# A change to a kernel

A Trainium2 kernel in raw Bass. Each change is traced through the code before it is run; then its result is given, and at the end why.

## The inputs

From the reference program:

~~~python
D_MODEL = 1024
BATCH = 1
SEQ = 512
DEPTH = 2
HEAD_DIM = 64
D_MIX = D_MODEL
D_FF = 2816
PLE_DIM = 256
ROPE_THETA = 10000.0
LN_EPS = 1e-5
RMS_EPS = 1e-6
NEG_INF = -1e30
LOG_FLOOR = 1e-30
ATTN_QBLK = 128
NSA_WIDTH = D_MIX // 4
NSA_HEADS = NSA_WIDTH // HEAD_DIM
NSA_KV = 1
CMP_LEN = 32
CMP_STRIDE = 16
CMP_HID = 256
SEL_BLOCK = 64
SEL_TOPN = 16
SEL_FORCE = 1e4
NSA_WINDOW = 512
NSA_QBLK = SEL_BLOCK
SWA_WIDTH = D_MIX // 4
SWA_HEADS = SWA_WIDTH // HEAD_DIM
SWA_KV = 2
SWA_WINDOW = 128
HGRN_WIDTH = D_MIX // 2
HGRN_HEADS = 4
HGRN_DIM = HGRN_WIDTH // HGRN_HEADS
HGRN_CHUNK = 64
N_IN = (NSA_WIDTH + 6 * NSA_KV * HEAD_DIM + 3 * NSA_HEADS
        + SWA_WIDTH + 2 * SWA_KV * HEAD_DIM + 4 * HGRN_WIDTH)
kernel_name = 'hybrid_nsa_swa_hgrn2_macaron_deepnorm'
_drawn_inputs = setup_inputs
def setup_inputs(seed: int = 0) -> dict:
    key = jax.random.key(seed)
    ks = jax.random.split(key, 20)
    f32 = jnp.float32
    beta = (8.0 * DEPTH) ** -0.25
    def nrm(k, shape, scale):
        return jax.random.normal(k, shape, f32) * scale
    return {
        'x': nrm(ks[0], (BATCH, SEQ, D_MODEL), 1.0),
        'p': nrm(ks[1], (DEPTH, BATCH, SEQ, PLE_DIM), 1.0),
        'ln_g': 1.0 + nrm(ks[2], (DEPTH, 3, D_MODEL), 0.02),
        'ln_b': nrm(ks[3], (DEPTH, 3, D_MODEL), 0.02),
        'ffn_w_gu': nrm(ks[4], (DEPTH, 2, D_MODEL, 2 * D_FF), D_MODEL ** -0.5),
        'ffn_w_down': nrm(ks[5], (DEPTH, 2, D_FF, D_MODEL), beta * D_FF ** -0.5),
        'w_in': nrm(ks[6], (DEPTH, D_MODEL, N_IN), D_MODEL ** -0.5),
        'w_out': nrm(ks[7], (DEPTH, D_MIX, D_MODEL), beta * D_MIX ** -0.5),
        'cmp_pos': nrm(ks[8], (DEPTH, CMP_LEN, HEAD_DIM), 0.1),
        'cmp_k_w1': nrm(ks[9], (DEPTH, CMP_LEN * HEAD_DIM, CMP_HID), (CMP_LEN * HEAD_DIM) ** -0.5),
        'cmp_k_w2': nrm(ks[10], (DEPTH, CMP_HID, HEAD_DIM), CMP_HID ** -0.5),
        'cmp_v_w1': nrm(ks[11], (DEPTH, CMP_LEN * HEAD_DIM, CMP_HID), (CMP_LEN * HEAD_DIM) ** -0.5),
        'cmp_v_w2': nrm(ks[12], (DEPTH, CMP_HID, HEAD_DIM), CMP_HID ** -0.5),
        'swa_sinks': nrm(ks[13], (DEPTH, SWA_HEADS), 0.5),
        'hgrn_lb_raw': nrm(ks[14], (DEPTH, HGRN_WIDTH), 0.1),
        'hgrn_norm_g': 1.0 + nrm(ks[15], (DEPTH, HGRN_WIDTH), 0.02),
        'ple_w': nrm(ks[16], (DEPTH, PLE_DIM, D_MODEL), beta * PLE_DIM ** -0.5),
        'ple_gate_w': nrm(ks[17], (DEPTH, D_MODEL, D_MODEL), D_MODEL ** -0.5),
        'ple_gate_b': nrm(ks[18], (DEPTH, D_MODEL), 0.02),
    }
def setup_inputs(seed=0):
    import zlib
    import numpy as np
    out = dict(_drawn_inputs(seed))
    spreads = {}
    factors = {'cmp_pos': 7.947,
     'cmp_k_w1': 4.628,
     'cmp_k_w2': 4.836,
     'swa_sinks': 8.0,
     'hgrn_lb_raw': 4.548,
     'hgrn_norm_g': 8.0,
     'ple_gate_b': 8.0}
    for name, (base, spread) in spreads.items():
        noise = np.random.default_rng([zlib.crc32(name.encode()), seed]).standard_normal(out[name].shape)
        drawn = base * np.exp(spread * noise) if base else spread * noise
        out[name] = __import__('jax').numpy.asarray(drawn.astype(out[name].dtype))
    for name, factor in factors.items():
        out[name] = (out[name] * factor).astype(out[name].dtype)
    return out
~~~

## The kernel

This version passes the check below. Parts that the changes do not touch are left out, as marked.

~~~python
from contextlib import ExitStack
import numpy as np
import concourse.bass as bass
from concourse import mybir
F32 = mybir.dt.float32
F32R = mybir.dt.float32r
ALU = mybir.AluOpType
ACT = mybir.ActivationFunctionType
AX = mybir.AxisListType
P = 128
D_MODEL, SEQ, DEPTH, D_FF, PLE_DIM = 1024, 512, 2, 2816, 256
HEAD_DIM, NSA_HEADS, SWA_HEADS, HGRN_HEADS = 64, 4, 4, 4
CMP_LEN, CMP_STRIDE, CMP_HID = 32, 16, 256
N_CMP = (SEQ - CMP_LEN) // CMP_STRIDE + 1
DT = D_MODEL // P
FT = D_FF // P
QT = SEQ // P
# ... lines 18 to 28 left out
T_Q, T_CMP, T_SLC, T_WIN, T_GATE, T_SQ, T_SK, T_SV, T_HQ, T_HF, T_HI, T_HG = 0, 2, 3, 4, 5, 6, 8, 9, 10, 14, 18, 22
C_ID, C_ROT, C_DUP, C_ROTDUP, C_BAND, C_CAUSAL, C_CMP = (P * k for k in range(7))
C_MASK = C_BAND
NC = 32
C_HG = C_CMP + QT * NC
# ... lines 34 to 46 left out
        for half in (0, 64):
# ... lines 48 to 59 left out
        same = (s // (2 * m)) == (t // (2 * m))
# ... lines 61 to 66 left out
def build(nc, x, p, ln_g, ln_b, ffn_w_gu, ffn_w_down, w_in, w_out, cmp_pos, cmp_k_w1, cmp_k_w2, cmp_v_w1,
          cmp_v_w2, swa_sinks, hgrn_lb_raw, hgrn_norm_g, ple_w, ple_gate_w, ple_gate_b, consts_d, rope_d, out):
    with ExitStack() as whole:
        def place(at, name, shape, dt=F32):
            tile = nc.alloc_sbuf_tensor_at(name, shape, dt, offset=at[0])
            at[0] += 4 * int(np.prod(shape[1:]))
            at[0] += -at[0] % 32
            assert at[0] <= SBUF_END
            return tile
        ps = whole.enter_context(nc.psum_tensor("banks", [P, 8, 512], F32))
        low = [SBUF_BEGIN]
        ident = place(low, "ident", [P, P])
        mean_w = place(low, "mean_w", [P, P])
        mask_r = place(low, "mask_r", [P, C_HG - C_MASK], F32R)
        ident_r = place(low, "ident_r", [P, P], F32R)
# ... lines 82 to 97 left out
        SIZE = {"y_raw": (2, 4, 2), "y_ok": DT, "m0_mm": 1, "squared": DT, "sq_used": DT - 1, "acc": DT - 2,
                "mean_mm": 1, "sq_mm": 1, "d2_out": 1, "v_out": 1, "r_out": 1, "scaled": DT, "affine": DT, "x_hi": DT, "x_lo": DT,
                "gate_done": FT, "h_done": FT, "h_hi": FT, "h_lo": FT,
                "p_in": 16 * QT, "p_turned": PT_, "p_hi": PT_, "p_lo": PT_, "e_act": DT, "e_done": DT,
                "misc_in": 16 * 4, "aux_in": 16 * 3, "rope_in": 16 * 2, "made": 4, "out_act": 13, "out_dve": 13,
                "a0": 4, "d0": 4, "a1": 4, "d1": 4, "d2": 4, "p2": 4, "a2": 4, "d3": 4, "c_mm": 16, "att_done": 16,
                "b4_mm": 17, "b4_out": 17, "st_mm": 12, "st_out": 12, "pv_done": 16, "o_raw": 4, "sq_done": 4, "ms_mm": 4,
# ... lines 105 to 114 stand in the diff
            sems[name] = nc.alloc_semaphore(name)
        raw_in = [nc.alloc_semaphore(f"raw_in{k}") for k in range(RAW)]
        def upto(name, i, n):
            size = SIZE[name]
            if isinstance(size, int):
                return sems[name], size * i + n
            return sems[name], (i // len(size)) * sum(size) + sum(size[:i % len(size)]) + n
        steps = {"dve": 0, "act": 0}
        def then(eng, which, ins):
            ins.then_inc(sems[f"{which}_step"], 1)
            steps[which] += 1
            eng.wait_ge(sems[f"{which}_step"], steps[which])
        def piece_of(w, layer, k0, kt, c0, n=P):
            return w[layer].rearrange("(t p) n -> p t n", p=P)[:, k0:k0 + kt, c0:c0 + n]
        stream, split_at, first_of, cmp_at = [], [], {}, {}
        def add(src, kt, n=P, split=True, cmp=None):
            if split:
                split_at.append(len(stream))
            stream.append((src, kt, n, len(split_at) - 1 if split else None, cmp))
        DOWN = ((0, 8), (8, 8), (16, 6))
        for layer in range(DEPTH):
# ... lines 136 to 172 left out
        def load_piece(sp, c):
            src, kt, n, _n, _cmp = stream[c]
            if c >= RAW:
# ... lines 176 to 178 left out
                else:
                    sp.wait_ge(sems["cmp_mm"], cmp + 1)
            sp.dma_start(raw_view(c), src).then_inc(raw_in[c % RAW], 16)
# ... lines 182 to 185 left out
        def split_hi(act, n):
# ... lines 187 to 192 left out
            act.activation(part_view(whi, n), raw_view(c).rearrange("p k n -> p (k n)"), ACT.Copy).then_inc(sems["hi_done"], 1)
# ... lines 194 to 205 left out
        def multiply(pe, n, bank, hi, lo, first=True, last=True, ks=None, ready=None, finish=True):
            kt = stream[split_at[n]][1]
            ks = range(kt) if ks is None else ks
            pe.wait_ge(sems["lo_done"], n + 1)
            slot = n % SPLIT
            for i, k in enumerate(ks):
                if ready:
                    ready(k)
                mm = three(pe, ps[:, bank, :], whi[:, slot, k, :], wlo[:, slot, k, :], hi(k), lo(k),
                           first and i == 0, last and i == len(ks) - 1)
            if finish:
                mm.then_inc(sems["mm_done"], 1)
        def multiply_first(pe, n, banks, version):
            for u in range(3):
                pe.wait_ge(sems["lo_done"], n + u + 1)
            for k in range(DT + 1):
# ... lines 222 to 227 left out
                if k:
                    pe.wait_ge(*upto("x_lo", version, k))
                    for u in range(3):
                        slot = (n + u) % SPLIT
                        mm = pe.matmul(ps[:, banks[u], :], whi[:, slot, k - 1, :], xlo[:, k - 1, :], start=False, stop=(k == DT))
                        if k == DT:
                            mm.then_inc(sems["mm_done"], 1)
# ... lines 235 to 243 left out
        def m0_pe(pe, i, tiles):
            for j in range(tiles):
                pe.wait_ge(*upto("y_raw", i, j + 1))
                mm = pe.matmul(ps[:, 6, :], mean_w[:], xT[:, j, :], start=(j == 0), stop=(j == tiles - 1))
            mm.then_inc(sems["m0_mm"], 1)
        def norm_act(act, i, version, between):
# ... lines 250 to 254 left out
            act.activation(shift[:], shift[:], ACT.Exp, scale=-0.5).then_inc(sems["r_out"], 1)
            for j in range(DT):
# ... lines 257 to 259 left out
                act.activation(xhi[:, j, :], xT[:, j, :], ACT.Identity, bias=b, scale=g).then_inc(sems["x_hi"], 1)
                act.activation(xT[:, j, :], xT[:, j, :], ACT.Identity, bias=b, scale=g).then_inc(sems["affine"], 1)
# ... lines 262 to 309 left out
        def ffn_pe(pe, layer, half):
# ... lines 311 to 317 left out
            for j in range(DT):
                for part, (k0, kt) in enumerate(DOWN):
# ... lines 320 to 329 left out
                    if (j, part) == (3, 0) and half:
                        pe.wait_ge(*upto("p_in", layer, 16 * QT))
                        for k in range(PT_):
                            for t in range(QT):
                                mm = pe.transpose(ps[:, 2 + k, t * P:(t + 1) * P], pin[:, t, k * P:(k + 1) * P], ident[:])
# ... lines 335 to 454 left out
        E_BANK, G_BANK = (0, 1, 2, 6, 7, 0, 4, 5), (3, 4, 5, 1, 2, 3, 6, 7)
        def embed_pe(pe, layer, at_, tiles):
# ... lines 457 to 461 left out
            for j in tiles:
# ... lines 463 to 465 left out
                for k in range(PT_):
                    mm = three(pe, ps[:, E_BANK[j], :], hi[:, k, m * P:(m + 1) * P], lo[:, k, m * P:(m + 1) * P],
                               phi[:, k, :], plo[:, k, :], k == 0, k == PT_ - 1)
            if tiles[-1] == whole_[-1]:
                mm.then_inc(sems["mm_done"], 1)
        def turn_out(pe, layer, tiles):
            for j in tiles:
                pe.wait_ge(*upto("e_done", layer, max(j + 1, 6)))
                if j >= 4:
                    pe.wait_ge(*upto("emptied", 1, j - 3))
                for t in range(QT):
                    mm = pe.transpose(ps[:, j % 4, t * P:(t + 1) * P], xT[:, j, t * P:(t + 1) * P], ident[:])
                mm.then_inc(sems["turned"], 1)
# ... lines 479 to 497 left out
        def ple_act(act, layer):
# ... lines 499 to 506 left out
            def x_high(j):
                act.wait_ge(sems["mm_done"], n0 + 11)
                act.wait_ge(*upto("e_done", layer, max(j + 1, 6)))
                act.activation(xhi[:, j, :], xT[:, j, :], ACT.Copy).then_inc(sems["x_hi"], 1)
# ... lines 511 to 565 left out
        at_m = [low[0]]
        proj = place(at_m, "proj", [P, 22, SEQ])
        lev = place(at_m, "lev", [P, 2 * LEVELS, SEQ])
        hmask = place(at_m, "hmask", [P, (LEVELS + 1) * P])
        rotm = place(at_m, "rotm", [P, 3 * P])
        reset = place(at_m, "reset", [P, SEQ])
        lsp = place(at_m, "lsp", [P, SEQ])
        lsg = place(at_m, "lsg", [P, SEQ])
        karg = place(at_m, "karg", [P, SEQ])
        logf = place(at_m, "logf", [P, SEQ])
        cum = place(at_m, "cum", [P, SEQ])
        qkd = place(at_m, "qkd", [P, 4, SEQ])
        v_tok = place(at_m, "v_tok", [P, 2, QT, P])
        att = place(at_m, "att", [P, 2, P])
        kd_t = place(at_m, "kd_t", [P, P])
        state = place(at_m, "state", [P, 2, P])
        dec = place(at_m, "dec", [P, 2, QT])
# ... lines 583 to 591 stand in the diff
        anyv = place(at_m, "anyv", [P, 1])
        mx = place(at_m, "mx", [P, 2, 2])
        nb = place(at_m, "nb", [P, 2, 2])
        sums = place(at_m, "sums", [P, 2, 2])
        rec = place(at_m, "rec", [P, 2, 2])
        e_sink = place(at_m, "e_sink", [P, 2, 2])
        assert at_m[0] <= STAGE_END
        var, rms, pos2 = xsum, shift, kd_t[0:CMP_LEN, :]
        cos, sin, sin_part = lsp, lsg, (karg, logf)
        prob = lev[:, 4:8, :].rearrange("p (a b) n -> p a b n", b=2)
        prob_t = lev[:, 8:14, :].rearrange("p (a b) n -> p a b n", b=2)
# ... lines 603 to 609 stand in the diff
                ("q", T_Q, 0, T_HQ), ("q", T_Q + 1, 0, T_HQ + 1), ("k", T_SLC, 0, T_HF), ("k", T_WIN, 0, T_HF + 1))
        QS_DONE = (1, 2, 2, 2, 3, 4, 4, 4)
        BLK = (T_HQ + 3, T_HF + 3)
# ... lines 613 to 619 left out
        def chunk_tile(s):
            return lev[:, ORDER[s] - T_HG, :] if ORDER[s] >= T_HG else proj[:, ORDER[s], :]
        def level(h, lv):
            return lev[:, LEVELS * (h % 2) + lv, :]
        def qd_of(h):
            return qkd[:, h % 2, :]
        def kd_of(h):
            return qkd[:, 2 + h % 2, :]
        def pairs(t, lv, side):
            return t.rearrange("p (b s m) -> p s b m", s=2, m=1 << lv)[:, side]
        def last_of(t, lv):
            m = 1 << lv
            v = t.rearrange("p (b s m) -> p s b m", s=2, m=m)[:, 0, :, m - 1:m]
            return v.broadcast_to([P, SEQ // (2 * m), m])
        def tokens(c):
            return slice(c * P, (c + 1) * P)
        def half(hh):
            return slice(64 * hh, 64 * hh + 64)
# ... lines 638 to 647 left out
        def in_pe(pe, layer):
            i, version, n0 = mix_of(layer)
            def values_turned(h):
# ... lines 651 to 653 left out
                for c in range(QT):
                    mm = pe.transpose(ps[:, 4, tokens(c)], proj[:, T_HI + h, tokens(c)], ident[:])
                mm.then_inc(sems["b4_mm"], 1)
            def products(n):
# ... lines 658 to 670 left out
                if c < QT - 1:
                    pe.wait_ge(*upto("b4_out", layer, b4_k(h, c)))
                    pe.transpose(ps[:, 4, 0:P], kd_of(h)[:, tok], ident[:]).then_inc(sems["b4_mm"], 1)
                elif h + 1 < H:
                    values_turned(h + 1)
                else:
                    pe.wait_ge(*upto("b4_out", layer, 4 * H))
                    for u, t in enumerate((T_SLC, T_WIN)):
                        projected(pe, layer, t)
                        for c in range(QT):
                            mm = pe.transpose(ps[:, 4, 256 * u + 64 * c:256 * u + 64 * c + 64], proj[64:128, t, tokens(c)],
                                              ident[64:128, 64:128])
                    mm.then_inc(sems["b4_mm"], 1)
            def outputs(n):
# ... lines 685 to 696 left out
                pe.matmul(ps[:, 6, tok], v_tok[:, h % 2, c, :], att[:, n % 2, :], start=(c == 0), stop=True).then_inc(sems["pv_done"], 1)
            def rotate(rs):
# ... lines 699 to 705 left out
                for m, first in ((2, 0), (1, 1)):
                    for r in rs:
                        kind, src, row, _dst = ROPE[r]
                        bank = 2 + 2 * (r % 2) + first
                        if kind == "k":
                            mm = pe.matmul(ps[:, bank, :], rotm[row:row + 64, m * P:(m + 1) * P], proj[row:row + 64, src, :], start=True, stop=True)
                        elif first == 0:
                            mm = pe.matmul(ps[:, bank, :], rotm[:, 0:P], proj[:, src, :], start=True, stop=True)
                        else:
                            continue
                        if first or kind == "q":
                            mm.then_inc(sems["rope_mm"], 1)
            multiply_first(pe, n0, (0, 1, 2), version)
            for s in range(3, N_IN):
# ... lines 720 to 722 left out
                if s == 4:
                    pe.wait_ge(*upto("misc_in", layer, 16 * 4))
                    pe.transpose(ps[:, 7, 0:CMP_LEN], pos2, ident[0:CMP_LEN, 0:CMP_LEN]).then_inc(sems["pos_turned"], 1)
# ... lines 726 to 739 left out
                if s >= FIRST_ROPE:
                    r = 2 * (s - FIRST_ROPE)
                    if r == 0:
                        pe.wait_ge(*upto("att_done", layer, STEPS))
# ... lines 744 to 746 left out
        def in_act(act, layer):
            i, version, n0 = mix_of(layer)
            def out(s):
# ... lines 750 to 752 left out
                act.activation(chunk_tile(s), ps[:, chunk_bank(s), :], ACT.Copy).then_inc(sems["out_act"], 1)
# ... lines 754 to 775 left out
            def values_out(h):
                act.wait_ge(*upto("b4_mm", layer, b4_v(h) + 1))
                if h >= 2:
                    act.wait_ge(*upto("pv_done", layer, QT * (h - 1)))
                act.activation(v_tok[:, h % 2].rearrange("p c d -> p (c d)"), ps[:, 4, :], ACT.Copy).then_inc(sems["b4_out"], 1)
            out(0)
            out(2)
            for s in range(3, N_IN + 1):
# ... lines 784 to 802 left out
                for g in range(H):
                    if n == squares_step(g):
# ... lines 805 to 807 left out
                        act.activation(rms[:], proj[:, T_HI + g, :], ACT.Square).then_inc(sems["sq_done"], 1)
                    if n == squares_step(g) + 1:
                        act.wait_ge(*upto("ms_out", layer, g + 1))
                        then(act, "act", act.activation(rms[:], var[:], ACT.Ln))
                        act.activation(rms[:], rms[:], ACT.Exp, scale=-0.5).then_inc(sems["rs_act"], 1)
            act.preload_act_table_set("exp_and_others")
        def in_dve(dve, layer):
# ... lines 815 to 820 left out
            def part(h, k):
# ... lines 822 to 841 left out
                if k == 2:
                    dve.wait_ge(*upto("d1", layer, h + 1))
                    if h >= 2:
                        dve.wait_ge(*upto("pv_done", layer, QT * (h - 1)))
# ... lines 846 to 850 left out
                if k == 3:
# ... lines 852 to 856 left out
                    dve.tensor_tensor(qd_of(h), qd_of(h), proj[:, T_HQ + h, :], ALU.mult).then_inc(sems["d3"], 1)
            def keep_state(n):
                h, c = n // QT, n % QT
                dve.wait_ge(*upto("st_mm", layer, 3 * h + c + 1))
                if n:
                    dve.wait_ge(*upto("pv_done", layer, n))
# ... lines 863 to 868 left out
            def choose(n):
                dve.wait_ge(*upto("c_mm", layer, n + 1))
                if n >= 2:
                    dve.wait_ge(*upto("pv_done", layer, n - 1))
                for lv in range(LEVELS, -1, -1):
                    chosen = hmask[:, tokens(lv)].bitcast(mybir.dt.int32)
                    one, all_ = ps[:, 2 + lv // 4, tokens(lv % 4)], att[:, n % 2, :]
                    if lv < LEVELS:
                        chosen, one, all_ = (pairs(v, lv, 1) for v in (chosen, one, all_))
# ... lines 878 to 881 left out
            def rotate(r):
                kind, src, row, dst = ROPE[r]
# ... lines 884 to 896 left out
            def cut_blocks(kv):
# ... lines 898 to 902 left out
                for s_ in range(2):
                    for up in range(2):
                        src = full[:, 16 * up:16 * up + 16 * N_CMP].rearrange("p (n l s) -> p s l n", l=8, s=2)[:, s_]
# ... lines 906 to 910 left out
            for s in range(3, N_IN + 1):
# ... lines 912 to 926 left out
                for g in range(H):
                    if n == QT * g + QT:
                        dve.wait_ge(*upto("pv_done", layer, n))
                        dve.tensor_copy(proj[:, T_HI + g, :], ps[:, 6, :]).then_inc(sems["o_raw"], 1)
# ... lines 931 to 949 left out
        def in_pool(pool, layer):
# ... lines 951 to 956 left out
            for h in range(H):
                pool.wait_ge(*upto("d1", layer, h + 1))
                if h >= 2:
                    pool.wait_ge(*upto("pv_done", layer, QT * (h - 1)))
# ... lines 961 to 963 left out
            pool.wait_ge(*upto("c_mm", layer, STEPS))
            for kv in range(2):
                d = pool.memset(blocks_of(kv)[:, :, N_CMP:32], 0.0)
            d.then_inc(sems["blk_zero"], 1)
            pool.wait_ge(*upto("rope_in", layer, 32))
            for r in range(8):
                kind, src, row, dst = ROPE[r]
# ... lines 971 to 976 stand in the diff
            sp.wait_ge(*upto("sq_mm", 3 * layer, 1))
            sp.dma_start(hmask[:], consts_d[:, C_HG:C_END]).then_inc(sems["misc_in"], 16)
            for hh in range(2):
                sp.dma_start(pos2[:, half(hh)], cmp_pos[layer]).then_inc(sems["misc_in"], 16)
            sp.dma_start(rotm[:], consts_d[:, C_ROT:C_ROT + 3 * P]).then_inc(sems["misc_in"], 16)
            load_until(sp, state, split_at[n0 + 12])
            for hh in range(2):
                sp.dma_start(w2k[:, :, half(hh)], cmp_k_w2[layer].rearrange("(t p) n -> p t n", p=P)).then_inc(sems["aux_in"], 16)
            sp.dma_start(w2v[:], cmp_v_w2[layer].rearrange("(t p) n -> p t n", p=P)).then_inc(sems["aux_in"], 16)
# ... lines 986 to 991 left out
        SWA, SLC, WIN = range(3)
        SWA_N, GROUPS = 2 * QT, 4
        units = [(SWA, g, i, max(i - 1, 0)) for g in range(2) for i in range(QT)]
        units += [(kind, g, i, 0) for g in range(2) for i in range(QT) for kind in (SLC, WIN)]
        UNITS = len(units)
        ENDS = (QT - 1, 2 * QT - 1, 4 * QT - 1, 6 * QT - 1)
        GROUP_TILE = (2, 3, 0, 1)
# ... lines 999 to 1013 stand in the diff
            return ps[:, 4, :].rearrange("p (h n) -> p h n", h=2)[:, :, 0:width(n)]
        def value_of(kind, g, c):
            if kind == SWA:
                return v_tok[:, 1, c, 64 * g:64 * g + 64]
            u = kind - SLC
            return v_tok[:, 0, 2 * u + c // 2, 64 * (c % 2):64 * (c % 2) + 64]
        def heads_pe(pe, layer):
            i_norm, version, n0 = mix_of(layer)
            w0 = n0 + N_IN
            def scores(n):
# ... lines 1024 to 1038 stand in the diff
                    evicted(n - 1)
                if n == SWA_N:
                    pe.wait_ge(*upto("hid_dve", layer, 1))
                for hh in range(2):
                    b, c0 = (4, 2 * P * hh) if units[n][0] == SWA else (4 + hh, 0)
                    for c in range(width(n) // P):
                        mm = pe.transpose(ps[:, b, c0 + c * P:c0 + (c + 1) * P], prob[:, n % 2, hh, tokens(c)], ident[:])
                mm.then_inc(sems["pt_ready"], 1)
            def values(n):
                kind, g, i, k0 = units[n]
                evicted(n)
                if n == 0:
                    pe.wait_ge(*upto("sv_out", layer, 1))
                elif n - 1 in ENDS:
                    pe.wait_ge(*upto("o_lo", layer, ENDS.index(n - 1) + 1))
                blocks = width(n) // P
                for c in range(blocks):
                    for hh in range(2):
                        mm = pe.matmul(ps[half(hh), 6, tokens(i)], value_of(kind, g, k0 + c), prob_t[:, n % 3, hh, tokens(c)],
# ... lines 1058 to 1068 stand in the diff
                    c = CMP_TURNS.index(n)
                    if c == 0:
                        pe.wait_ge(*upto("blk_done", layer, 2))
                    at_k, at_v = cmp_at[layer, 0, c], cmp_at[layer, 1, c]
                    for one in (at_k, at_v):
                        pe.wait_ge(raw_in[one % RAW], 16 * (one // RAW + 1))
                    for k in range(4):
                        for kv, one in enumerate((at_k, at_v)):
                            mm = pe.matmul(ps[32 * kv:32 * kv + 32, 5, 0:CMP_HID], blocks_of(kv)[:, 4 * c + k, :], w_cmp(one)[:, k, :],
                                           start=(c == 0 and k == 0), stop=(c == 3 and k == 3))
                    mm.then_inc(sems["cmp_mm"], 1)
                if n == HID_TURN:
                    pe.wait_ge(*upto("half_done", layer, 3))
                    pe.wait_ge(*upto("hid_dve", layer, 1))
                    for m in range(2):
                        mm = pe.transpose(ps[:, 7, 64 * m:64 * m + 64], hid_t[:, m * P:(m + 1) * P], ident[0:64, 0:64])
                    mm.then_inc(sems["hid_turned"], 1)
                if n == KC_TURN:
                    pe.wait_ge(*upto("aux_in", layer, 16 * 3))
                    pe.wait_ge(*upto("hid_out", layer, 1))
# ... lines 1089 to 1098 stand in the diff
                        for i in range(QT):
# ... lines 1100 to 1117 stand in the diff
                if c == 0:
                    pe.wait_ge(*upto("gates_in", layer, 1))
# ... lines 1120 to 1127 stand in the diff
            def att_piece(a, ks, bank, first=True, last=True):
                multiply(pe, w0 + DT + a, bank, lambda k: xhi[:, k, :], lambda k: xlo[:, k, :], first=first, last=last, ks=ks, finish=last)
            def squared(j):
# ... lines 1131 to 1134 left out
            for t, bank, sem, wide in ((T_SV, 6, "sv_turned", P), (T_GATE, 7, "gate_turned", 32)):
                projected(pe, layer, t)
                for c in range(QT):
                    mm = pe.transpose(ps[:, bank, wide * c:wide * (c + 1)], proj[0:wide, t, tokens(c)], ident[0:wide, 0:wide])
                mm.then_inc(sems[sem], 1)
            pe.wait_ge(*upto("out_act", layer, 13))
            pe.wait_ge(*upto("out_dve", layer, 13))
            pe.wait_ge(*upto("rope_out", layer, 4))
# ... lines 1143 to 1157 stand in the diff
                    pe.wait_ge(*upto("o_lo", layer, GROUPS - 1))
                    att_piece(a, (2, 3, 0), a, last=False)
            pe.wait_ge(*upto("o_lo", layer, GROUPS))
# ... lines 1161 to 1181 left out
        def heads_act(act, layer):
            i_norm, version, n0 = mix_of(layer)
            w0 = n0 + N_IN
            def out_hi(g):
                act.wait_ge(*upto("v_done", layer, ENDS[g] + 1))
                act.activation(xhi[:, GROUP_TILE[g], :], ps[:, 6, :], ACT.Copy).then_inc(sems["o_hi"], 1)
            def between(n):
                if n == 0:
                    act.wait_ge(*upto("gate_turned", layer, 1))
                    src = ps[:, 7, 0:P].rearrange("p (c d) -> p c d", d=32)[:, :, 0:3 * NSA_HEADS]
                    act.activation(gates[:], src, ACT.Tanh, scale=0.5).then_inc(sems["gates_in"], 1)
                    act.wait_ge(*upto("sv_turned", layer, 1))
                    act.activation(v_tok[:, 1].rearrange("p c d -> p (c d)"), ps[:, 6, :], ACT.Copy).then_inc(sems["sv_out"], 1)
                    act.wait_ge(*upto("rope_out", layer, 8))
                    act.wait_ge(sems["mm_done"], w0)
                if n < H:
                    if n >= 2:
                        act.wait_ge(*upto("hg_gated", layer, n - 1))
                    act.activation((lsp, lsg)[n % 2][:], lev[:, n, :], ACT.Tanh, scale=0.5).then_inc(sems["hg_act"], 1)
                if 1 <= n <= H:
                    act.wait_ge(*upto("hg_gated", layer, n))
                    act.activation(xhi[:, 3 + n, :], proj[:, T_HI + n - 1, :], ACT.Copy).then_inc(sems["hg_hi"], 1)
                if n == HID_ACT:
                    act.wait_ge(*upto("cmp_mm", layer, 4))
# ... lines 1206 to 1226 stand in the diff
                if n < UNITS:
                    kind, w_ = units[n][0], width(n)
                    act.wait_ge(*upto("nb_ready", layer, n + 1))
                    if n >= 2:
                        act.wait_ge(*upto("pt_ready", layer, n - 1))
                    if kind == SWA:
                        act.activation(e_sink[:, n % 2, :], e_sink[:, n % 2, :], ACT.Exp)
                    for hh in range(2):
# ... lines 1235 to 1249 stand in the diff
            act.preload_act_table_set("natural_log_exp_and_others")
            for a in range(4, DT):
                split_hi(act, w0 + DT + a)
# ... lines 1253 to 1260 left out
        def heads_dve(dve, layer):
            i_norm, version, n0 = mix_of(layer)
            w0 = n0 + N_IN
            def between(n):
                if n - 1 in CHUNK_TURNS:
                    c = CHUNK_TURNS.index(n - 1)
                    dve.wait_ge(sems["mm_done"], w0 + c + 1)
                    dve.scalar_tensor_tensor(out=xT[:, c, :], in0=xT[:, c, :], scalar=ALPHA, in1=ps[:, 7, :],
                                             op0=ALU.mult, op1=ALU.add).then_inc(sems["half_done"], 1)
                if n == 0:
                    dve.wait_ge(*upto("gates_in", layer, 1))
                    then(dve, "dve", dve.tensor_scalar(gates[:], gates[:], 0.5, 0.5, ALU.mult, ALU.add))
                    then(dve, "dve", dve.tensor_scalar(anyv[:], c_mat(C_CMP, 1), -1.0, None, ALU.is_ge))
                    g0 = gates[:, 0, :].rearrange("p (h b) -> p b h", b=3)[:, 0]
                    then(dve, "dve", dve.tensor_scalar(g0, g0, anyv[:, 0:1], None, ALU.mult))
                if n < H:
                    dve.wait_ge(*upto("hg_act", layer, n + 1))
                    z, o = lev[:, n, :], proj[:, T_HI + n, :]
                    then(dve, "dve", dve.scalar_tensor_tensor(out=z, in0=(lsp, lsg)[n % 2][:], scalar=1.0, in1=z, op0=ALU.add, op1=ALU.mult))
                    dve.tensor_tensor(o, o, z, ALU.mult).then_inc(sems["hg_gated"], 1)
                if 1 <= n <= H:
                    dve.wait_ge(*upto("hg_hi", layer, n))
                    dve.tensor_tensor(xlo[:, 3 + n, :], proj[:, T_HI + n - 1, :], xhi[:, 3 + n, :], ALU.subtract).then_inc(sems["hg_lo"], 1)
                if n == HID_DVE:
                    dve.wait_ge(*upto("hid_act", layer, 1))
                    dve.scalar_tensor_tensor(out=hid_t, in0=hid_t, scalar=1.0, in1=ps[0:64, 5, 0:CMP_HID],
                                             op0=ALU.add, op1=ALU.mult).then_inc(sems["hid_dve"], 1)
                if n == SC_TURN:
                    dve.wait_ge(*upto("sc_ready", layer, 1))
                    sc = ps[:, 7, :].rearrange("p (u n) -> p u n", n=NC)
                    then(dve, "dve", dve.tensor_reduce(st_cmp[:, 0, :], sc, AX.X, ALU.max))
                    dve.tensor_tensor(p_cmp, sc, st_cmp[:, 0, :, None].broadcast_to([P, UN, NC]), ALU.subtract).then_inc(sems["sc_sub"], 1)
                if n == SC_TURN + 1:
                    dve.wait_ge(*upto("sc_exp", layer, 1))
                    then(dve, "dve", dve.tensor_reduce(st_cmp[:, 1, :], p_cmp[:, :, 0:N_CMP], AX.X, ALU.add))
                    then(dve, "dve", dve.reciprocal(st_cmp[:, 2, :], st_cmp[:, 1, :]))
                    for g in range(2):
                        gc = gates[:, :, :].rearrange("p i (h b) -> p b i h", b=3)[:, 0, :, 2 * g:2 * g + 2]
# ... lines 1299 to 1308 stand in the diff
                kind, g, i, k0 = units[n]
                w_ = width(n)
# ... lines 1311 to 1320 stand in the diff
                    then(dve, "dve", dve.scalar_tensor_tensor(out=m2, in0=m2, scalar=SCALE, in1=two_sinks, op0=ALU.mult, op1=ALU.max))
                    dve.tensor_tensor(es, two_sinks, m2, ALU.subtract)
                    dve.tensor_scalar(nb2, m2, -1.0, None, ALU.mult).then_inc(sems["nb_ready"], 1)
                else:
                    dve.tensor_scalar(nb2, m2, -SCALE, None, ALU.mult).then_inc(sems["nb_ready"], 1)
            def normalise(n):
                kind, g, i, k0 = units[n]
                w_, s2, r2 = width(n), sums[:, n % 2, :], rec[:, n % 2, :]
                dve.wait_ge(*upto("exp_done", layer, n + 1))
                if kind == SWA:
                    then(dve, "dve", dve.tensor_tensor(s2, s2, e_sink[:, n % 2, :], ALU.add))
                then(dve, "dve", dve.reciprocal(r2, s2))
                if kind != SWA:
                    gk = gates[:, i, :].rearrange("p (h b) -> p b h", b=3)[:, kind, 2 * g:2 * g + 2]
                    then(dve, "dve", dve.tensor_tensor(r2, r2, gk, ALU.mult))
                for hh in range(2):
                    d = dve.tensor_scalar(prob[:, n % 2, hh, 0:w_], prob[:, n % 2, hh, 0:w_], rec[:, n % 2, hh:hh + 1], None, ALU.mult)
                d.then_inc(sems["p_norm"], 1)
            def out_lo(g):
                dve.wait_ge(*upto("o_hi", layer, g + 1))
                j = GROUP_TILE[g]
                dve.tensor_tensor(xlo[:, j, :], ps[:, 6, :], xhi[:, j, :], ALU.subtract).then_inc(sems["o_lo"], 1)
            for n in range(UNITS + 3):
                if n < UNITS:
# ... lines 1345 to 1359 stand in the diff
            def add(a, bank, sem):
                dve.wait_ge(sems["mm_done"], w0 + DT + a + 1)
                dve.tensor_tensor(xT[:, a, :], xT[:, a, :], ps[:, bank, :], ALU.add).then_inc(sems[sem], 1)
# ... lines 1363 to 1395 left out
        masks = place(at_s, "masks", [P, C_HG - C_MASK])
        xo = xin
        def start_sp(sp, state):
            sp.dma_start(ident[:], consts_d[:, C_ID:C_ID + P]).then_inc(sems["ident_in"], 16)
# ... lines 1400 to 1404 left out
            for src, r0, n in ((ln_g.rearrange("l t (j q) -> (l t j) q", q=P), PG, 24 * DEPTH),
# ... lines 1406 to 1409 left out
                sp.dma_start(rows[r0:r0 + n, :], src).then_inc(sems["rows_in"], 16)
            sp.dma_start(masks[:], consts_d[:, C_MASK:C_HG]).then_inc(sems["masks_in"], 16)
# ... lines 1412 to 1415 left out
        def start_pe(pe):
            pe.wait_ge(sems["ident_in"], 16)
            for j in range(DT):
                if j % 4 == 0:
                    pe.wait_ge(sems[f"x_in{j // 4}"], 16 * QT)
                if j >= 5:
                    pe.wait_ge(*upto("emptied", 0, j - 4))
                for t in range(QT):
                    mm = pe.transpose(ps[:, 3 + j % 5, tokens(t)], xin[:, t, tokens(j)], ident[:])
                mm.then_inc(sems["turned"], 1)
            pe.wait_ge(*upto("emptied", 0, 4))
            pe.wait_ge(sems["rows_in"], 16 * 5)
            pe.transpose(ps[:, 6, 0:P], rows[:], ident[:]).then_inc(sems["par_in"], 1)
        def start_act(act):
            act.preload_act_table_set("natural_log_exp_and_others")
            for j in range(DT):
                act.wait_ge(*upto("emptied", 0, j + 1))
                act.activation(xhi[:, j, :], xT[:, j, :], ACT.Copy).then_inc(sems["x_hi"], 1)
# ... lines 1434 to 1444 left out
        def start_dve(dve):
            for j in range(DT + 1):
                if j < DT:
                    dve.wait_ge(*upto("turned", 0, j + 1))
                    dve.tensor_copy(xT[:, j, :], ps[:, 3 + j % 5, :]).then_inc(sems["emptied"], 1)
# ... lines 1450 to 1477 left out
        def out_tile(act, j):
            act.wait_ge(*upto("turned", 1, j + 1))
            act.activation(xo[:, :, tokens(j)], ps[:, j % 4, :].rearrange("p (t n) -> p t n", n=P), ACT.Copy).then_inc(sems["emptied"], 1)
        def end_sp(sp):
            for f in range(2):
                sp.wait_ge(*upto("emptied", 1, 4 * f + 4))
# ... lines 1484 to 1548 left out
~~~

## The check

Each version is built for the chip and then run in the instruction-level simulator with its race detector on. The run must end, and the outputs must be finite and agree with the reference within bounds. A version can fail by a data race, a semaphore race, a deadlock, NaN or inf, wrong values, a read of memory that it has not written, or a refusal by the build. The simulator fills memory that was never written with NaN and refuses most reads of bytes that still belong to an earlier tile. The race detector takes semaphore waits and drains, with what follows from them, as order. Queue order serves between TensorE's matmuls and transposes, except in the row-tile case below; on another engine it does not order a compute instruction's write after an earlier compute instruction's read, whatever the distance. It also counts as data races, when nothing orders them, two engines on one PSUM bank and 32-partition quadrant, reads included; two matmuls from different row tiles of one tiling mode into one bank and quadrant; and two Pool instructions in which different Q7 cores both read or both write the same 16 partitions, the cores being counted from each operand's start partition. A wait on an engine's compute instruction covers its earlier compute instructions. Most reads of SBUF or PSUM bytes last written under another tensor's name are refused, padding included.

## Change 1, to the kernel above

~~~diff
--- before.py
+++ after.py
@@ -105,10 +105,10 @@
                 "ms_out": 4, "rs_act": 4, "o_done": 4, "pos_turned": 1, "pos_out": 1, "blk_zero": 1, "blk_done": 2,
                 "rope_mm": 8, "rope_cos": 4, "rope_step": 8, "rope_out": 8,
                 "sv_turned": 1, "sv_out": 1, "gate_turned": 1, "gates_in": 1, "hg_act": 4, "hg_gated": 4, "hg_hi": 4, "hg_lo": 4,
-                "cmp_mm": 4, "hid_act": 1, "hid_dve": 1, "hid_turned": 1, "hid_out": 1, "kc_mm": 1, "kc_out": 3,
-                "sc_ready": 1, "sc_sub": 1, "sc_exp": 1, "pc_done": 1, "pct_ready": 4, "pct_act": 2, "pct_dve": 2,
+                "cmp_mm": 4, "hid_act": 1, "hid_dve": 1, "hid_turned": 1, "hid_out": 1, "vc_zero": 1, "kc_mm": 1, "kc_out": 6,
+                "sc_ready": 1, "sc_sub": 1, "sc_exp": 1, "pc_done": 1, "pct_ready": 1, "pct_out": 1,
                 "half_done": DT, "s_ready": 24, "nb_ready": 24, "exp_done": 24, "p_norm": 24, "pt_ready": 24,
-                "ev_act": 20, "ev_dve": 20, "v_done": 24, "o_hi": 4, "o_lo": 4, "turned": DT, "emptied": DT}
+                "ev_act": 24, "v_done": 24, "o_hi": 4, "o_lo": 4, "turned": DT, "emptied": DT}
         sems = {name: nc.alloc_semaphore(name) for name in SIZE}
         for name in ("hi_done", "lo_done", "mm_done", "dve_step", "act_step", "ident_in", "x_in0", "x_in1", "rows_in", "masks_in", "sinks_in",
                      "par_in", "lbt", "lba", "fixed", "stored"):
@@ -583,9 +583,8 @@
         pos_t = place(at_m, "pos_t", [P, CMP_LEN])
         w2k = place(at_m, "w2k", [P, 2, P])
         w2v = place(at_m, "w2v", [P, 2, HEAD_DIM])
-        hid = place(at_m, "hid", [P, 2, 64])
+        hid = place(at_m, "hid", [P, 2, 32])
         kc = place(at_m, "kc", [P, 2, NC])
-        vc = place(at_m, "vc", [P, HEAD_DIM])
         UN = NSA_HEADS * QT
         st_cmp = place(at_m, "st_cmp", [P, 3, UN])
         gates = place(at_m, "gates", [P, QT, 3 * NSA_HEADS])
@@ -603,7 +602,9 @@
         sq_m = [lev[:, 0, :], lev[:, 1, :]]
         hid_t = karg[0:64, 0:CMP_HID]
         p_cmp = cum[:, :].rearrange("p (u n) -> p u n", n=NC)
-        pt_cmp = qkd[0:N_CMP, :, :].rearrange("p a (b n) -> p (a b) n", n=P)
+        pt_cmp = qkd[:, 0, :]
+        vc = qkd[:, 1, 0:4 * HEAD_DIM].rearrange("p (a n) -> p a n", a=4)
+        hid_v = qkd[:, 2, 0:2 * P].rearrange("p (m a n) -> p m a n", m=2, a=4)
         H, STEPS, FIRST_STEP, N_IN = HGRN_HEADS, HGRN_HEADS * QT, 7, 26
         FIRST_ROPE = FIRST_STEP + STEPS
         ROPE = (("q", T_SQ, 0, T_SQ), ("q", T_SQ + 1, 0, T_SQ + 1), ("k", T_SK, 0, T_HQ + 2), ("k", T_SK, 64, T_HF + 2),
@@ -971,6 +972,8 @@
                 if kind == "q":
                     pool.wait_ge(*upto("rope_mm", layer, r + 1))
                     pool.tensor_tensor(proj[:, dst, :], proj[:, src, :], cos[:], ALU.mult).then_inc(sems["rope_cos"], 1)
+            pool.wait_ge(*upto("pv_done", layer, STEPS))
+            pool.memset(vc, 0.0).then_inc(sems["vc_zero"], 1)
         def mix_sp(sp, state, layer):
             i, version, n0 = mix_of(layer)
             load_until(sp, state, split_at[n0 + 5] + 1)
@@ -999,15 +1002,11 @@
         KH = DT // 2
         CMP_TURNS = (0, 2, 3, 5)
         HID_ACT, HID_DVE, HID_TURN, KC_TURN, SC_TURN, PCT_TURN = 6, 7, 8, 9, 10, 12
-        CHUNK_TURNS = (5, 6, 7, 11, 16, 17, 18, 19)
-        SPLIT_TURNS = (4, 5, 6, 8, 13, 15, 16, 17, 19, 20, 21, 22)
+        CHUNK_TURNS = (5, 6, 7, 11, 14, 15, 16, 17)
+        SPLIT_TURNS = (4, 5, 6, 8, 13, 14, 15, 16, 18, 19, 20, 21)
         def width(n):
             kind, g, i, k0 = units[n]
             return (i + 1 - k0) * P
-        ev_a, ev_d = [], []
-        for n in range(UNITS):
-            ev_a.append((ev_a[-1] if n else 0) + (n >= SWA_N or n % 2 == 0))
-            ev_d.append((ev_d[-1] if n else 0) + (n >= SWA_N or n % 2 == 1))
         def c_mat(c, n=P):
             return mask_r[:, c - C_MASK:c - C_MASK + n]
         def turned_both(n):
@@ -1024,15 +1023,17 @@
                 kind, g, i, k0 = units[n]
                 if n >= 2:
                     pe.wait_ge(*upto("exp_done", layer, n - 1))
+                w_ = width(n)
+                wm = w_ if kind == SWA else P
                 for hh in range(2):
                     qs = proj[half(hh), (T_SQ if kind == SWA else T_HQ) + g, tokens(i)]
                     ks = ((T_HQ + 2, T_HF + 2)[g], T_HF, T_HF + 1)[kind]
-                    mm = pe.matmul(ps[:, 2 * (n % 2) + hh, 0:width(n)], qs, proj[half(hh), ks, k0 * P:(i + 1) * P], start=True, stop=True)
+                    pe.matmul(ps[:, 2 * (n % 2) + hh, 0:w_], qs, proj[half(hh), ks, k0 * P:(i + 1) * P], start=True, stop=False)
+                for hh in range(2):
+                    mm = pe.matmul(ps[:, 2 * (n % 2) + hh, w_ - wm:w_], ident_r[:], c_mat(C_CAUSAL + P - wm, wm), start=False, stop=True)
                 mm.then_inc(sems["s_ready"], 1)
             def evicted(n):
-                pe.wait_ge(*upto("ev_act", layer, ev_a[n]))
-                if ev_d[n]:
-                    pe.wait_ge(*upto("ev_dve", layer, ev_d[n]))
+                pe.wait_ge(*upto("ev_act", layer, n + 1))
             def turn(n):
                 pe.wait_ge(*upto("p_norm", layer, n + 1))
                 if n:
@@ -1058,11 +1059,11 @@
                                        start=(c == 0 and (kind == SWA or (kind == SLC and i == 0))),
                                        stop=(kind == SWA and c == blocks - 1))
                 if n in ENDS[2:]:
-                    pe.wait_ge(*upto("pct_act", layer, g + 1))
-                    pe.wait_ge(*upto("pct_dve", layer, g + 1))
-                    for hh in range(2):
-                        turned = pt_cmp[:, (2 * g + hh) * QT:(2 * g + hh + 1) * QT, :].rearrange("p a n -> p (a n)")
-                        mm = pe.matmul(ps[half(hh), 6, :], vc[0:N_CMP, :], turned, start=False, stop=True)
+                    pe.wait_ge(*upto("pct_out", layer, 1))
+                    for i4 in range(QT):
+                        for hh in range(2):
+                            mm = pe.matmul(ps[half(hh), 6, tokens(i4)], vc[:, (2 * i4 + hh) % 4, :], pt_cmp[:, tokens(2 * g + i4 // 2)],
+                                           start=False, stop=(i4 == QT - 1))
                 mm.then_inc(sems["v_done"], 1)
             def compressed(n):
                 if n in CMP_TURNS:
@@ -1089,10 +1090,11 @@
                     for m in range(2):
                         pe.matmul(ps[:, 7, 0:N_CMP], w2k[:, m, :], hid[:, m, 0:N_CMP], start=(m == 0), stop=(m == 1))
                     for m in range(2):
-                        mm = pe.matmul(ps[0:N_CMP, 7, P:P + HEAD_DIM], hid[:, m, 32:32 + N_CMP], w2v[:, m, :], start=(m == 0), stop=(m == 1))
+                        mm = pe.matmul(ps[:, 7, P:P + HEAD_DIM], hid_v[:, m].rearrange("p a n -> p (a n)"), w2v[:, m, :],
+                                       start=(m == 0), stop=(m == 1))
                     mm.then_inc(sems["kc_mm"], 1)
                 if n == SC_TURN:
-                    pe.wait_ge(*upto("kc_out", layer, 3))
+                    pe.wait_ge(*upto("kc_out", layer, 6))
                     masks = c_mat(C_CMP, QT * NC).rearrange("p (i z n) -> p i z n", z=1, n=NC).broadcast_to([P, QT, 2, NC])
                     for g in range(2):
                         pe.matmul(ps[:, 7, g * 2 * QT * NC:(g + 1) * 2 * QT * NC], ident_r[:], masks, start=True, stop=False)
@@ -1100,18 +1102,11 @@
                             o = ps[:, 7, (g * QT + i) * 2 * NC:(g * QT + i + 1) * 2 * NC]
                             mm = pe.matmul(o, proj[:, T_Q + g, tokens(i)], kc[:, :, :].rearrange("p s n -> p (s n)"), start=False, stop=(i == QT - 1))
                     mm.then_inc(sems["sc_ready"], 1)
-                if PCT_TURN <= n < PCT_TURN + 4:
-                    h = n - PCT_TURN
-                    if h == 0:
-                        pe.wait_ge(*upto("pc_done", layer, 1))
-                        pe.wait_ge(*upto("half_done", layer, 4))
-                    elif h % 2:
-                        pe.wait_ge(*upto("pct_act", layer, h // 2 + 1))
-                    else:
-                        pe.wait_ge(*upto("pct_dve", layer, h // 2))
-                    for i in range(QT):
-                        p4 = p_cmp[:, (h // 2 * QT + i) * 2 + h % 2, 0:N_CMP]
-                        mm = pe.transpose(ps[0:N_CMP, 7, tokens(i)], p4, ident[:])
+                if n == PCT_TURN:
+                    pe.wait_ge(*upto("pc_done", layer, 1))
+                    pe.wait_ge(*upto("half_done", layer, 4))
+                    for u4 in range(4):
+                        mm = pe.transpose(ps[:, 7, tokens(u4)], p_cmp[:, 4 * u4:4 * u4 + 4, :].rearrange("p u n -> p (u n)"), ident[:])
                     mm.then_inc(sems["pct_ready"], 1)
             def chunk(n):
                 c = CHUNK_TURNS.index(n)
@@ -1120,8 +1115,8 @@
                     pe.wait_ge(*upto("hg_lo", layer, 4))
                 elif n == SC_TURN + 1:
                     pe.wait_ge(*upto("sc_sub", layer, 1))
-                elif n == PCT_TURN + 4:
-                    pe.wait_ge(*upto("pct_dve", layer, 2))
+                elif n == PCT_TURN + 2:
+                    pe.wait_ge(*upto("pct_out", layer, 1))
                 else:
                     pe.wait_ge(*upto("half_done", layer, c))
                 multiply(pe, w0 + c, 7, lambda k: xhi[:, KH + k, :], lambda k: xlo[:, KH + k, :])
@@ -1143,15 +1138,15 @@
             scores(0)
             pe.wait_ge(*upto("rope_out", layer, 8))
             for n in range(UNITS + 3):
+                if n >= 3:
+                    values(n - 3)
                 if n + 1 < UNITS:
                     scores(n + 1)
-                if n >= 3:
-                    values(n - 3)
-                if 1 <= n <= UNITS:
-                    turn(n - 1)
                 compressed(n)
                 if n in CHUNK_TURNS:
                     chunk(n)
+                if 1 <= n <= UNITS:
+                    turn(n - 1)
                 if n >= UNITS:
                     a = n - UNITS
                     pe.wait_ge(*upto("exp_done", layer, UNITS if a == 2 else UNITS - 1))
@@ -1206,21 +1201,24 @@
                     act.activation(hid_t, ps[0:64, 5, 0:CMP_HID], ACT.Tanh, scale=0.5).then_inc(sems["hid_act"], 1)
                 if n == HID_TURN:
                     act.wait_ge(*upto("hid_turned", layer, 1))
-                    act.activation(hid[:, :, :].rearrange("p a n -> p (a n)"), ps[:, 7, 0:P], ACT.Copy).then_inc(sems["hid_out"], 1)
+                    turned = ps[:, 7, 0:P].rearrange("p (m b n) -> p m b n", m=2, b=2)
+                    act.activation(hid[:], turned[:, :, 0, :], ACT.Copy)
+                    act.activation(hid_v, turned[:, :, 1:2, :].broadcast_to([P, 2, 4, 32]), ACT.Copy).then_inc(sems["hid_out"], 1)
                 if n == KC_TURN:
                     act.wait_ge(*upto("kc_mm", layer, 1))
                     act.wait_ge(*upto("made", layer, 4))
+                    act.wait_ge(*upto("vc_zero", layer, 1))
                     for s_ in range(2):
                         act.activation(kc[half(s_), s_, 0:N_CMP], ps[half(s_), 7, 0:N_CMP], ACT.Copy, scale=0.5).then_inc(sems["kc_out"], 1)
-                    act.activation(vc[0:N_CMP, :], ps[0:N_CMP, 7, P:P + HEAD_DIM], ACT.Copy, scale=0.5).then_inc(sems["kc_out"], 1)
+                    for q4 in range(4):
+                        rows_ = slice(32 * q4, 32 * q4 + 32)
+                        act.activation(vc[rows_, q4, :], ps[rows_, 7, P:P + HEAD_DIM], ACT.Copy, scale=0.5).then_inc(sems["kc_out"], 1)
                 if n == SC_TURN + 1:
                     act.wait_ge(*upto("sc_sub", layer, 1))
                     act.activation(p_cmp, p_cmp, ACT.Exp, scale=SCALE).then_inc(sems["sc_exp"], 1)
-                if n in (PCT_TURN, PCT_TURN + 2):
-                    h = n - PCT_TURN
-                    act.wait_ge(*upto("pct_ready", layer, h + 1))
-                    act.activation(pt_cmp[:, QT * h:QT * (h + 1), :].rearrange("p a n -> p (a n)"), ps[0:N_CMP, 7, :],
-                                   ACT.Copy).then_inc(sems["pct_act"], 1)
+                if n == PCT_TURN + 1:
+                    act.wait_ge(*upto("pct_ready", layer, 1))
+                    act.activation(pt_cmp, ps[:, 7, :], ACT.Copy).then_inc(sems["pct_out"], 1)
                 if n in SPLIT_TURNS:
                     split_hi(act, w0 + SPLIT_TURNS.index(n))
             for n in range(UNITS + 3):
@@ -1235,15 +1233,13 @@
                         e = act.activation(prob[:, n % 2, hh, 0:w_], ps[:, 2 * (n % 2) + hh, 0:w_], ACT.Exp, scale=SCALE,
                                            bias=nb[:, n % 2, hh:hh + 1], accum_out=sums[:, n % 2, hh:hh + 1])
                     e.then_inc(sems["exp_done"], 1)
-                if 2 <= n < UNITS + 2 and (n - 2 >= SWA_N or n % 2 == 0):
+                if 2 <= n < UNITS + 2:
                     m = n - 2
                     act.wait_ge(*upto("pt_ready", layer, m + 1))
                     if m >= 3:
                         act.wait_ge(*upto("v_done", layer, m - 2))
-                    if units[m][0] == SWA:
-                        act.activation(prob_t[:, m % 3, :, 0:width(m)], turned_both(m), ACT.Copy).then_inc(sems["ev_act"], 1)
-                    else:
-                        act.activation(prob_t[:, m % 3, 0, 0:width(m)], ps[:, 4, 0:width(m)], ACT.Copy).then_inc(sems["ev_act"], 1)
+                    src = turned_both(m) if units[m][0] == SWA else ps[:, 4:6, 0:width(m)]
+                    act.activation(prob_t[:, m % 3, :, 0:width(m)], src, ACT.Copy).then_inc(sems["ev_act"], 1)
                 if n - 3 in ENDS:
                     out_hi(ENDS.index(n - 3))
                 between(n)
@@ -1299,10 +1295,6 @@
                         rc = st_cmp[:, 2, 2 * QT * g:2 * QT * (g + 1)].rearrange("p (i s) -> p i s", s=2)
                         then(dve, "dve", dve.tensor_tensor(rc, rc, gc, ALU.mult))
                     dve.tensor_tensor(p_cmp, p_cmp, st_cmp[:, 2, :, None].broadcast_to([P, UN, NC]), ALU.mult).then_inc(sems["pc_done"], 1)
-                if n in (PCT_TURN + 1, PCT_TURN + 3):
-                    h = n - PCT_TURN
-                    dve.wait_ge(*upto("pct_ready", layer, h + 1))
-                    dve.tensor_copy(pt_cmp[:, QT * h:QT * (h + 1), :].rearrange("p a n -> p (a n)"), ps[0:N_CMP, 7, :]).then_inc(sems["pct_dve"], 1)
                 if n in SPLIT_TURNS:
                     split_lo(dve, w0 + SPLIT_TURNS.index(n))
             def row_max(n):
@@ -1311,10 +1303,6 @@
                 m2, nb2, es = mx[:, n % 2, :], nb[:, n % 2, :], e_sink[:, n % 2, :]
                 all_ = ps[:, 2 * (n % 2):2 * (n % 2) + 2, 0:w_]
                 dve.wait_ge(*upto("s_ready", layer, n + 1))
-                wm = w_ if kind == SWA else P
-                masks = c_mat(C_CAUSAL + P - wm, wm)
-                tail = all_[:, :, w_ - wm:w_]
-                then(dve, "dve", dve.tensor_tensor(tail, tail, masks[:, None, :].broadcast_to([P, 2, wm]), ALU.add))
                 then(dve, "dve", dve.tensor_reduce(m2, all_, AX.X, ALU.max))
                 if kind == SWA:
                     two_sinks = sinks[:, SWA_HEADS * layer + 2 * g:SWA_HEADS * layer + 2 * g + 2]
@@ -1345,15 +1333,6 @@
                     row_max(n)
                 if 1 <= n <= UNITS:
                     normalise(n - 1)
-                if 2 <= n < UNITS + 2 and (n - 2 >= SWA_N or n % 2 == 1):
-                    m = n - 2
-                    dve.wait_ge(*upto("pt_ready", layer, m + 1))
-                    if m >= 3:
-                        dve.wait_ge(*upto("v_done", layer, m - 2))
-                    if units[m][0] == SWA:
-                        dve.tensor_copy(prob_t[:, m % 3, :, 0:width(m)], turned_both(m)).then_inc(sems["ev_dve"], 1)
-                    else:
-                        dve.tensor_copy(prob_t[:, m % 3, 1, 0:width(m)], ps[:, 5, 0:width(m)]).then_inc(sems["ev_dve"], 1)
                 if n - 3 in ENDS:
                     out_lo(ENDS.index(n - 3))
                 between(n)
~~~

### Trace

1. Hunks in order.
- SIZE: `vc_zero` 1 added, `kc_out` 6, `pct_ready` 1, `pct_out` 1, `ev_act` 24. `pct_act`, `pct_dve` and `ev_dve` are gone.
- Placement: `hid` becomes [128,2,32] and the tile `vc` is removed. `pt_cmp`, `vc` and `hid_v` become views of `qkd` rows 0, 1 and 2.
- Pool: memset of `vc`.
- Turns: later chunks at 14..17, splits moved.
- `scores`: the mask is added by an `ident_r` matmul into banks 0..3. `evicted` waits only on `ev_act`.
- `values`: block-diagonal compressed product into bank 6.
- `compressed`: `hid_v` product, `kc_out` 6, four full transposes.
- Chunk wait at turn 14. The PE loop order becomes values, scores, compressed, chunk, turn.
- ACT: hid, vc, pt_cmp and all evictions. DVE: mask add, pt copies and evictions removed.

2. Counts. `kc_out` gets 2 from the kc halves and 4 from the q4 loop, so 6 as waited. `ev_act` is raised at n=2..25, 24 times, and `evicted(n)` asks n+1. `pct_out`, `pct_ready` and `vc_zero` are raised once per layer each. Printed code has no leftover `ev_dve` or `pct_act`; omitted lines cannot be judged.

3. Does the mask matmul cover the right columns? SWA with w_=256 gives wm=256 and start C_CAUSAL-128 = C_BAND. SWA with w_=128 gives C_CAUSAL. SLC with w_=512 gives columns 384:512 of the causal mask. These are the slices the removed DVE add used. The first matmul is `start=True`, which sets the bits on its columns, so `start=False` adds. No matmul with `stop=True` writes columns 0:384; the Trainium skill says `last_mm` has no effect beyond 0x0, so on the chip the values stand.

4. Row tiles: the score matmul for hh=1 uses rows 64..127, and the mask uses all 128 rows, into the same bank 2*(n%2)+1. Is that a conflict? The check names two row tiles of one tiling mode. A 64-row tile and the full array are different modes, and the two 64-row score matmuls go to different banks. Matmuls start and complete in program order per the Trainium skill's TensorE page. The rule as stated is not met.

5. Does PE see `mask_r` and `ident_r` written before `scores(0)`? Their conversion lines are left out. PE has waited on `out_act` 13, `out_dve` 13 and `rope_out` by then, which covers startup work on ACT and DVE; a Pool writer could not be judged from here.

6. Removed DVE waits. `row_max(n)` now writes `mx[:, n%2]` with no mask step before it. The last readers are in row_max(n-2), and `then` waits in `normalise(n-3)` and `normalise(n-2)` lie between. At n=2 the `then` calls of `normalise(0)` serve. `nb[:, n%2]` was read by exp(n-2), and `scores(n)` waits `exp_done` n-1, so `s_ready` n+1 carries it. Ordered.

7. Deadlock through the new PE order. Trip n: `values(n-3)` needs ACT eviction of n-3 at ACT trip n-1, whose turn is PE trip n-2. `scores(n+1)` needs exp(n-1), ACT trip n-1. Both compressed and chunk now precede `turn(n-1)`; of the turns ACT trip n needs only turn(n-2), and DVE trip n needs exp(n-1).
- n=8: `half_done` 3 is raised in DVE between(8). Reachable.
- n=12: `pc_done` at DVE 11, `half_done` 4 at DVE 12 from the chunk of trip 11. Reachable without turn(11).
- n=14: `pct_out` comes from ACT 13.
- n=15, 16, 17: `half_done` 5, 6, 7 are raised in DVE trips 15, 16, 17, from chunks of trips 14, 15, 16.
- n=7: `values(4)` needs `o_lo` 1, DVE trip 6, from `values(3)` in trip 6.
- Last: values(23) in trip 26 needs ev_act 24, ACT trip 25.
No cycle.

8. Split turns: indices 4..7 are split at 13..16, and chunks use them at 14..17. Indices 8..11 are split at 18..21. SPLIT is not printed; the old table already split index 11 before any attention piece, so at least four slots exist. With four, index 8 needs chunk 4 (trip 14) and index 11 needs chunk 7 (trip 17). Each is earlier.

9. hid. Bank 7 columns are m*64 + b*32 + n, and the view `(m b n)` fits. b=0 goes to `hid`, and b=1 is broadcast four times into `hid_v`, shape [128,2,4,32]. Only the second activation raises `hid_out`, but a wait on an engine's compute instruction covers its earlier compute instructions. `qkd` row 2 held kd of h=0,2, last read by PE before `mm_done` w0, which ACT awaits.

10. vc. The product gives [128,64], with v repeated in each 32-row quadrant. ACT starts at 0, 32, 64, 96 with 32 rows each, 4-byte data. The memset waits `pv_done` 16, so PE reads of qd for h=3 are over; ACT waits `vc_zero` before writing. All bytes of `vc` are thus written under `qkd`. Pool writes start at partition 0, so the cores agree.

11. Is row 31 safe? It was never read before. Block column 31 is memset to zero, so its hidden value is (1+tanh 0)*0 = 0 and row 31 of v is 0. `p_cmp` column 31 is written by full-width sub, exp and mult. The max runs over all 32 columns, so exp is at most 1, and the reciprocal was already required finite for the other columns. A finite value times 0 adds nothing.

12. Index match. u = g*8 + 2*i + hh. Transpose u4 holds u=4*u4.., so u4 = 2g + i//2 and quadrant (2i+hh)%4. `values` uses exactly `tokens(2 * g + i4 // 2)` and `(2 * i4 + hh) % 4`. For g=1, i=3, hh=1: u=15, block 3, quadrant 3. Correct. The bank 6 bits were set by the unit products, so it accumulates.

13. Bank use. PE rewrites bank 7 at trip 14 after `pct_out`. ACT's read of `ps[:, 4:6, ...]` begins with unit 8, and turn(8) waits `hid_dve`; turn(m) waits eviction of m-1. The eviction into `prob_t` slot m%3 waits `v_done` m-2. The tail piece in bank 0 follows exp of unit 22. No two engines meet.

14. Weighing: no printed line yields a fault. The riskiest new access is the full-array mask matmul onto a bank just written from row tile 64; it is closed by the modes differing and by in-order matmuls. Next is the `vc` memset, closed by `pool.wait_ge(*upto("pv_done", layer, STEPS))`. Remaining doubt sits in unprinted startup lines. The forecast is a pass.

Verdict before the run: it passes the check (chance of passing: 83 in 100).

### Result

The version passed the check. It also gave the right result on a Trainium2 chip.

## Why change 1 passed

A near version failed with a data race:

~~~text
PsumBankConflict: PSUM bank conflict (core 0): PE WRITE(banks) and the earlier PE WRITE(banks) both use PSUM bank 6, partitions 0-31, and nothing orders them: the earlier instruction is PE instruction #2839 and engine PE is only synchronized with PE instructions through #2804. PSUM collision: two Tensor Engine matmuls from different row tiles (stationary operands at SBUF partitions 0 and 64, tiling mode 32x64) write the same PSUM bank quadrant (partitions 0-63 and 0-63) without ordering. The PE array runs different row tiles of one tiling mode concurrently; on trn2 this is NRT error 1004 (PSUM_COLLISION) at 4 or more fp32 columns per matmul and silently wrong sums at 1-2 columns.
[cut]
~~~

From that version to this one (the hunks that bear on the fault; 2 others are left out):

~~~diff
--- before.py
+++ after.py
@@ -606,4 +604,6 @@
         p_cmp = cum[:, :].rearrange("p (u n) -> p u n", n=NC)
         pt_cmp = qkd[:, 0, :]
+        vc = qkd[:, 1, 0:4 * HEAD_DIM].rearrange("p (a n) -> p a n", a=4)
+        hid_v = qkd[:, 2, 0:2 * P].rearrange("p (m a n) -> p m a n", m=2, a=4)
         H, STEPS, FIRST_STEP, N_IN = HGRN_HEADS, HGRN_HEADS * QT, 7, 26
         FIRST_ROPE = FIRST_STEP + STEPS
@@ -973,4 +973,6 @@
                     pool.wait_ge(*upto("rope_mm", layer, r + 1))
                     pool.tensor_tensor(proj[:, dst, :], proj[:, src, :], cos[:], ALU.mult).then_inc(sems["rope_cos"], 1)
+            pool.wait_ge(*upto("pv_done", layer, STEPS))
+            pool.memset(vc, 0.0).then_inc(sems["vc_zero"], 1)
         def mix_sp(sp, state, layer):
             i, version, n0 = mix_of(layer)
@@ -1061,7 +1063,6 @@
                     for i4 in range(QT):
                         for hh in range(2):
-                            q4 = slice(32 * ((2 * i4 + hh) % 4), 32 * ((2 * i4 + hh) % 4) + 32)
-                            mm = pe.matmul(ps[half(hh), 6, tokens(i4)], vc[q4, :], pt_cmp[q4, tokens(2 * g + i4 // 2)], start=False,
-                                           stop=(i4 == QT - 1))
+                            mm = pe.matmul(ps[half(hh), 6, tokens(i4)], vc[:, (2 * i4 + hh) % 4, :], pt_cmp[:, tokens(2 * g + i4 // 2)],
+                                           start=False, stop=(i4 == QT - 1))
                 mm.then_inc(sems["v_done"], 1)
             def compressed(n):
@@ -1090,9 +1091,9 @@
                         pe.matmul(ps[:, 7, 0:N_CMP], w2k[:, m, :], hid[:, m, 0:N_CMP], start=(m == 0), stop=(m == 1))
                     for m in range(2):
-                        mm = pe.matmul(ps[:, 7, P:P + HEAD_DIM], hid_v[:, m, :, :].rearrange("p a n -> p (a n)"), w2v[:, m, :],
+                        mm = pe.matmul(ps[:, 7, P:P + HEAD_DIM], hid_v[:, m].rearrange("p a n -> p (a n)"), w2v[:, m, :],
                                        start=(m == 0), stop=(m == 1))
                     mm.then_inc(sems["kc_mm"], 1)
                 if n == SC_TURN:
-                    pe.wait_ge(*upto("kc_out", layer, 3))
+                    pe.wait_ge(*upto("kc_out", layer, 6))
                     masks = c_mat(C_CMP, QT * NC).rearrange("p (i z n) -> p i z n", z=1, n=NC).broadcast_to([P, QT, 2, NC])
                     for g in range(2):
@@ -1203,11 +1204,14 @@
                     turned = ps[:, 7, 0:P].rearrange("p (m b n) -> p m b n", m=2, b=2)
                     act.activation(hid[:], turned[:, :, 0, :], ACT.Copy)
-                    act.activation(hid_v[:], turned[:, :, 1:2, :].broadcast_to([P, 2, 4, 32]), ACT.Copy).then_inc(sems["hid_out"], 1)
+                    act.activation(hid_v, turned[:, :, 1:2, :].broadcast_to([P, 2, 4, 32]), ACT.Copy).then_inc(sems["hid_out"], 1)
                 if n == KC_TURN:
                     act.wait_ge(*upto("kc_mm", layer, 1))
                     act.wait_ge(*upto("made", layer, 4))
+                    act.wait_ge(*upto("vc_zero", layer, 1))
                     for s_ in range(2):
                         act.activation(kc[half(s_), s_, 0:N_CMP], ps[half(s_), 7, 0:N_CMP], ACT.Copy, scale=0.5).then_inc(sems["kc_out"], 1)
-                    act.activation(vc[:], ps[:, 7, P:P + HEAD_DIM], ACT.Copy, scale=0.5).then_inc(sems["kc_out"], 1)
+                    for q4 in range(4):
+                        rows_ = slice(32 * q4, 32 * q4 + 32)
+                        act.activation(vc[rows_, q4, :], ps[rows_, 7, P:P + HEAD_DIM], ACT.Copy, scale=0.5).then_inc(sems["kc_out"], 1)
                 if n == SC_TURN + 1:
                     act.wait_ge(*upto("sc_sub", layer, 1))
~~~

The compressed product in `values` is where the near version broke. It adds to bank 6, one product per `i4` and `hh`, and each product needs its own 32 rows of the turned probabilities. The near version cut both operands to those rows: `vc[q4, :]` and `pt_cmp[q4, ...]`. For `hh` = 0, `i4` = 0 gives rows 0-31 and `i4` = 1 gives rows 64-95, and both write `ps[half(0), 6, ...]`. Of the printed matmuls only these products write bank 6 from 32-row stationary operands, and with `hh` = 0 they fit the message: stationary operands at partitions 0 and 64, mode 32x64, bank 6, partitions 0-63. The message does not say which two values of `i4` collided. Their columns differ, but the bank and quadrant are the same.

The deciding rule is in the message and in the Trainium skill's PSUM page: different row tiles of one mode may not write one bank and quadrant unordered, and the PE queue does not order them.

This version reads all 128 rows: `vc[:, (2 * i4 + hh) % 4, :]`. Every such product is in the one full-height row tile. Slice `q4` of `vc` holds values only in its own quadrant and zero elsewhere, so unwanted rows add nothing. `pool.memset(vc, 0.0)` supplies the zeros after `pv_done` 16, four ACT copies fill the diagonal after `vc_zero`, and PE waits for `kc_out` 6, which is 2 + 4. The checker passed it, and the chip gave the right result.

The trace in hindsight. The forecast was right. Steps 10 to 12 cover what the new product needs for right values: the memset's order, the zero row 31, and the index match `(2 * i4 + hh) % 4`, where u = 15 gives block 3, quadrant 3. One clause of step 3 is misworded: for SLC with `w_` = 512 the mask operand is all 128 columns from `C_CAUSAL`, and 384:512 are the score columns that it is added to. Its conclusion, that the removed DVE add used the same slices, holds. The gap is one of coverage: row tiles were tested only for the scores and mask in step 4, and never for the bank 6 products, where the near version failed. Step 14 therefore ranked the mask matmul as riskiest. Step 5 rests on left-out startup lines, and step 8 infers the slot count because SPLIT is not printed. The result settles step 4's doubt in the checker: a 64-row score matmul followed by a 128-row mask matmul in one bank is accepted. The chip run also came out right.

To carry over. When small-K matmuls are packed by slicing operands at partitions 0, 32, 64 and 96, list which outputs share a PSUM bank and quadrant. If row tiles of one mode meet there unordered, full-height products with a stationary operand zeroed outside its block avoid the conflict, provided the zeros are ordered before the fill and the other operand is finite.
